# A change to a kernel

A Trainium2 kernel in raw Bass. Each change is traced through the code before it is run; then its result is given, and at the end why.

## The inputs

From the reference program:

~~~python
D_MODEL = 1024
BATCH = 1
SEQ = 256
DEPTH = 1
N_BRANCH = 4
BRANCH_W = D_MODEL // 4
HEAD_DIM = 64
POOL_WINDOWS = (2, 4, 8, 16)
POOL_GROUP = BRANCH_W // len(POOL_WINDOWS)
FOX_HEADS = BRANCH_W // HEAD_DIM
DSA_HEADS = BRANCH_W // HEAD_DIM
IDX_HEADS = 4
IDX_DIM = 64
DSA_TOPK = 256
CONV_W = 31
CONV_CH = BRANCH_W
N_GROUPS = 4
EXPERTS_PER_GROUP = 4
N_EXPERTS = N_GROUPS * EXPERTS_PER_GROUP
TOP_K_INNER = 2
D_FF_EXPERT = D_MODEL // 2
Q_BLOCK = 128
LN_EPS = 1e-5
NEG_INF = -1e30
DEEPNORM_ALPHA = (2.0 * DEPTH) ** 0.25
DEEPNORM_BETA = (8.0 * DEPTH) ** -0.25
SPLIT_SIZES = (
    BRANCH_W,
    FOX_HEADS * HEAD_DIM,
    FOX_HEADS * HEAD_DIM,
    FOX_HEADS * HEAD_DIM,
    FOX_HEADS,
    DSA_HEADS * HEAD_DIM,
    HEAD_DIM,
    HEAD_DIM,
    IDX_HEADS * IDX_DIM,
    IDX_DIM,
    IDX_HEADS,
    2 * CONV_CH,
    N_BRANCH * D_MODEL,
)
P_TOTAL = sum(SPLIT_SIZES)
kernel_name = "hybrid_pool_fox_dsa_conv_hmoe_deepnorm"
def setup_inputs(seed: int = 0) -> dict:
    key = jax.random.key(seed)
    ks = jax.random.split(key, 32)
    L, D = DEPTH, D_MODEL
    f32 = jnp.float32
    nrm = lambda k, shape, s: (jax.random.normal(k, shape, f32) * s)
    return {
        "x": nrm(ks[0], (BATCH, SEQ, D), 1.0),
        "ln_in_g": 1.0 + nrm(ks[1], (D,), 0.05),
        "ln_in_b": nrm(ks[2], (D,), 0.05),
        "w_in": nrm(ks[3], (L, D, P_TOTAL), D ** -0.5),
        "b_forget": 3.0 + nrm(ks[4], (L, FOX_HEADS), 0.5),
        "b_gate": nrm(ks[5], (L, N_BRANCH * D), 0.1),
        "pool_w": nrm(ks[6], (L, len(POOL_WINDOWS), POOL_GROUP, POOL_GROUP), POOL_GROUP ** -0.5),
        "pool_scale": 1.0 + nrm(ks[7], (L, BRANCH_W), 0.1),
        "conv_dw": nrm(ks[8], (L, CONV_W, CONV_CH), CONV_W ** -0.5),
        "conv_b": nrm(ks[9], (L, CONV_CH), 0.02),
        "conv_ln_g": 1.0 + nrm(ks[10], (L, CONV_CH), 0.05),
        "conv_ln_b": nrm(ks[11], (L, CONV_CH), 0.05),
        "w_branch": nrm(ks[12], (L, N_BRANCH, BRANCH_W, D), BRANCH_W ** -0.5),
        "w_out": nrm(ks[13], (L, D, D), D ** -0.5 * DEEPNORM_BETA),
        "ln1_g": 1.0 + nrm(ks[14], (L, D), 0.05),
        "ln1_b": nrm(ks[15], (L, D), 0.05),
        "router_g": nrm(ks[16], (L, D, N_GROUPS), D ** -0.5),
        "router_g_b": nrm(ks[17], (L, N_GROUPS), 0.01),
        "router_e": nrm(ks[18], (L, D, N_EXPERTS), D ** -0.5),
        "router_e_b": nrm(ks[19], (L, N_EXPERTS), 0.01),
        "expert_w_gate": nrm(ks[20], (L, N_EXPERTS, D, D_FF_EXPERT), D ** -0.5),
        "expert_w_up": nrm(ks[21], (L, N_EXPERTS, D, D_FF_EXPERT), D ** -0.5),
        "expert_w_down": nrm(ks[22], (L, N_EXPERTS, D_FF_EXPERT, D), D_FF_EXPERT ** -0.5 * DEEPNORM_BETA),
        "ln2_g": 1.0 + nrm(ks[23], (L, D), 0.05),
        "ln2_b": nrm(ks[24], (L, D), 0.05),
    }
def setup_inputs(seed=0):
    import zlib
    import numpy as np
    out = dict(_drawn_inputs(seed))
    spreads = {}
    factors = {'b_forget': 37.096,
     'b_gate': 3.403,
     'conv_b': 5.38,
     'conv_ln_g': 3.383,
     'conv_ln_b': 5.323,
     'router_g_b': 24.32,
     'router_e_b': 24.201}
    for name, (base, spread) in spreads.items():
        noise = np.random.default_rng([zlib.crc32(name.encode()), seed]).standard_normal(out[name].shape)
        drawn = base * np.exp(spread * noise) if base else spread * noise
        out[name] = __import__('jax').numpy.asarray(drawn.astype(out[name].dtype))
    for name, factor in factors.items():
        out[name] = (out[name] * factor).astype(out[name].dtype)
    return out
~~~

## The kernel

This version passes the check below. Parts that the changes do not touch are left out, as marked.

~~~python
import concourse.bass as bass
from concourse import mybir
from contextlib import ExitStack
def hybrid_trunk_kernel(nc: bass.Bass, a: dict, out: bass.AP):
    F32 = mybir.dt.float32
    I32 = mybir.dt.int32
    ALU = mybir.AluOpType
    ACT = mybir.ActivationFunctionType
    AX = mybir.AxisListType
    P = 128
    T, D = a["x"].shape[1], a["x"].shape[2]
    TB = T // P
    KC = D // P
    HALF = 512
# ... lines 15 to 20 left out
    NB = 4
    NG = a["router_g"].shape[2]
    NE = a["router_e"].shape[2]
    EPG = NE // NG
    DFF = a["expert_w_gate"].shape[3]
    FC = DFF // P
    PAIRS = NE // 2
    BODY = 4
    CAP = 64
# ... lines 30 to 33 left out
    TAKEN = -3e38
    EPS = 1e-5
# ... lines 36 to 49 left out
    e_gate = a["expert_w_gate"][0].rearrange("e (k p) f -> p e k f", p=P)
    e_up = a["expert_w_up"][0].rearrange("e (k p) f -> p e k f", p=P)
    e_down = a["expert_w_down"][0].rearrange("e (k p) d -> p e k d", p=P)
    out_v = out[0].rearrange("(t p) d -> p t d", p=P)
    vec_src, ROW, at = [], {}, 0
    for name, src in (("ln_in_g", a["ln_in_g"].rearrange("(c p) -> c p", p=P)),
                      ("ln_in_b", a["ln_in_b"].rearrange("(c p) -> c p", p=P)),
                      ("conv_dw", a["conv_dw"][0].rearrange("w (c p) -> (w c) p", p=P)),
                      ("pool_scale", a["pool_scale"][0].rearrange("(c p) -> c p", p=P)),
                      ("conv_b", a["conv_b"][0].rearrange("(c p) -> c p", p=P)),
                      ("conv_ln_g", a["conv_ln_g"][0].rearrange("(c p) -> c p", p=P)),
# ... lines 61 to 69 left out
    with ctx:
        def sb(name, shape, dt=F32):
            return ctx.enter_context(nc.sbuf_tensor(name, shape, dt))
        def sem(name):
            return ctx.enter_context(nc.semaphore(name))
        SLOTS = 6
        RING = 8
        ring = sb("ring", [P, RING, KC * HALF])
        gates = sb("gates", [P, 2, KC * HALF])
# ... lines 79 to 81 left out
        def early(part, shape, rows=P):
            n = 1
            for d in shape:
                n *= d
            at = place[part]
            place[part] += n
            assert place[part] <= (1 if part == 0 else 2) * KC * HALF
            v = (xflat if part == 3 else gflat)[0:rows, at:at + n]
            if len(shape) == 2:
                v = v.rearrange("p (a b) -> p a b", b=shape[1])
            if len(shape) == 3:
                v = v.rearrange("p (a b c) -> p a b c", b=shape[1], c=shape[2])
            return v
        hT = sb("hT", [P, KC, T])
        hn = sb("hn", [P, TB, D])
        work = sb("work", [P, TB, D])
        lnp = sb("lnp", [P, 2, D])
# ... lines 99 to 101 left out
        ident = sb("ident", [P, P])
        tri = sb("tri", [P, 3 * P])
# ... lines 104 to 108 left out
        desc4 = sb("desc4", [P, NG])
# ... lines 110 to 136 left out
        logit = [sb("logit0", [P, NH, P]), early(3, [NH, T])]
        alibi = sb("alibi", [P, NH, T])
        probT = early(3, [2, NH * P])
# ... lines 140 to 149 stand in the diff
        dispw = early(2, [TB, 2, CAP])
        comb = early(2, [TB * P])
        silu_g = early(2, [DFF])
        hexp = early(2, [DFF])
        hexT = early(2, [FC * P])
        yexp = early(2, [D])
        npass_f = sb("npass_f", [P, 8])
        npass_i = sb("npass_i", [P, 1], I32)
        acc = hn
        bank = ctx.enter_context(nc.psum_tensor("bank", [P, 8, HALF], F32))
# ... lines 160 to 166 left out
        s_slot = [sem(f"slot{i}_loaded") for i in range(RING)]
        s_lnp = sem("ln_params_loaded")
        s_bg = [sem(f"bgate{i}_loaded") for i in range(2)]
        s_wout = [sem(f"w_out{i}_loaded") for i in range(2)]
# ... lines 171 to 175 left out
        s_var = sem("row_variance_ready")
        s_std = sem("row_std_ready")
# ... lines 178 to 199 left out
        s_lg = sem("logits_ready")
# ... lines 201 to 216 left out
        s_mix = sem("branch_merged")
        s_mT = sem("merged_turned")
        s_mTo = sem("merged_turned_out")
        s_o = sem("output_projected")
        s_y1 = sem("residual_added")
        s_z1 = sem("layer1_normalised")
        s_zT = sem("layer1_turned")
        s_h1Ta = sem("layer1_turned_by_scalar")
        s_h1Td = sem("layer1_turned_by_vector")
        s_h1 = sem("layer1_output_ready")
        s_rt = sem("router_logits_in_psum")
        s_re = sem("router_exp_argument")
# ... lines 229 to 234 stand in the diff
        m_dispw = sem("weighted_dispatch_ready")
# ... lines 236 to 242 stand in the diff
        m_hT = sem("expert_hidden_turned")
# ... lines 244 to 249 stand in the diff
        m_c = sem("combined_in_psum")
        m_acc = sem("residual_sum_begun_or_added_to")
# ... lines 252 to 258 stand in the diff
        SLOT = {name: n % SLOTS for n, name in enumerate(FRONT)}
        LOAD = {name: n // SLOTS + 1 for n, name in enumerate(FRONT)}
        FIRST = [16 * sum(1 for n in range(len(FRONT)) if n % SLOTS == s) + {1: 32, 3: 16}.get(s, 0)
# ... lines 262 to 265 left out
        def loaded(eng, name):
            eng.wait_ge(s_slot[SLOT[name]], 16 * LOAD[name])
        IDXC, DSAC = BW + DH, BW + 2 * DH + 2 * NH
        USED = {"s_idx": (s_unit, 2), "s_dsa": (s_unit, 5), "s_fox": (s_unit, 7), "s_val": (s_unit, 9),
                "s_conv": (s_unit, 11)}
        USED.update({f"g{t}": (s_gate, 2 * t + 2) for t in range(8)})
        USED.update({f"wb{q}": (s_up, 8 * q + 8) for q in range(2)})
# ... lines 273 to 280 stand in the diff
                sp.dma_start(work[:, t, :], x_v[:, t, :]).then_inc(s_x[t], 16)
            sp.dma_start(slot("s_idx", IDXC), w_in[:, :, col["iq"]:col["iq"] + IDXC])\
                .then_inc(s_slot[0], 16)
            d = slot("s_dsa", DSAC)
            n = BW + 2 * DH
            sp.dma_start(d[:, :, 0:n], w_in[:, :, col["dq"]:col["dq"] + n]).then_inc(s_slot[1], 16)
            sp.dma_start(d[:, :, n:n + NH], w_in[:, :, col["iw"]:col["iw"] + NH]).then_inc(s_slot[1], 16)
            sp.dma_start(d[:, :, n + NH:n + 2 * NH], w_in[:, :, col["ff"]:col["ff"] + NH])\
                .then_inc(s_slot[1], 16)
            sp.dma_start(slot("s_fox"), w_in[:, :, col["fq"]:col["fq"] + 2 * BW]).then_inc(s_slot[2], 16)
# ... lines 291 to 295 left out
            for t in range(8):
                dq, n = divmod(t, NB)
                if t >= 2:
                    sp.wait_ge(s_gbias, t - 1)
                c = n * D + dq * HALF
                sp.dma_start(bgate[:, t % 2, :],
                             a["b_gate"][0][c:c + HALF].partition_broadcast(P)).then_inc(s_bg[t % 2], 16)
                slot_free(sp, 5 + t)
                c += col["gate"]
                sp.dma_start(slot(f"g{t}"), w_in[:, :, c:c + HALF]).then_inc(s_slot[SLOT[f"g{t}"]], 16)
            for dq in range(2):
# ... lines 307 to 314 stand in the diff
                if i == 4:
# ... lines 316 to 335 stand in the diff
            npass = sp.value_load(npass_i[0:1, 0:1], min_val=1, max_val=PASSES)
            with sp.If(npass > 1):
# ... lines 338 to 347 stand in the diff
            def link(ins):
                n[0] += 1
                ins.then_inc(s_pch, 1)
                pool.wait_ge(s_pch, n[0])
# ... lines 352 to 354 left out
            for r, src in vec_src[2:]:
                pool.dma_start(vrows[r:r + src.shape[0], :], src).then_inc(s_vr, 16)
# ... lines 357 to 393 left out
            for t in range(8):
                dq, nb = divmod(t, NB)
# ... lines 396 to 398 left out
                pool.tensor_tensor(g, g, bgate[:, t % 2, :].unsqueeze(1).broadcast_to([P, TB, HALF]),
                                   ALU.add).then_inc(s_gbias, 1)
            pool.wait_ge(s_lnp, 64)
# ... lines 402 to 407 stand in the diff
            def root(t):
# ... lines 409 to 418 stand in the diff
            for r, src in vec_src[:2]:
                act.dma_start(vrows[r:r + src.shape[0], :], src).then_inc(s_vin, 16)
            act.dma_start(bforget[:, :], a["b_forget"][0].partition_broadcast(P)).then_inc(s_bf, 16)
            act.dma_start(lnp[:, 0, :], a["ln_in_g"].partition_broadcast(P)).then_inc(s_lnp, 16)
            act.dma_start(lnp[:, 1, :], a["ln_in_b"].partition_broadcast(P)).then_inc(s_lnp, 16)
# ... lines 424 to 463 left out
            def exps(i):
# ... lines 465 to 467 left out
                for hh in range(NH):
                    last = act.activation(logit[b][:, hh, 0:n], logit[b][:, hh, 0:n], ACT.Exp,
                                          bias=smx[:, i // TB, b, 0, hh:hh + 1],
# ... lines 471 to 473 left out
            def turned(kc):
# ... lines 475 to 485 left out
            def gate_out(t, b):
                act.wait_ge(s_gate, 2 * t + b + 1)
                dq, nb = divmod(t, NB)
# ... lines 489 to 531 left out
            def sig(t):
                dq, nb = divmod(t, NB)
# ... lines 534 to 545 left out
            for c in range(2):
                last = act.activation(brT[:, 3, c, :], bank[:, 7, c * T:(c + 1) * T], ACT.Silu,
                                      bias=vcol[:, ROW["conv_ln_b"] + c:ROW["conv_ln_b"] + c + 1],
                                      scale=vcol[:, ROW["conv_ln_g"] + c:ROW["conv_ln_g"] + c + 1])
            last.then_inc(s_cbr, 1)
            act.wait_ge(s_hn, TB)
            act.dma_start(lnp[:, 0, :], a["ln1_g"][0].partition_broadcast(P)).then_inc(s_lnp, 16)
            act.dma_start(lnp[:, 1, :], a["ln1_b"][0].partition_broadcast(P)).then_inc(s_lnp, 16)
            for i in range(4):
                act.wait_ge(s_mT, i + 1)
                act.activation(hT[:, 2 * i:2 * i + 2, :],
# ... lines 557 to 585 stand in the diff
            pe.wait_ge(s_vin, 32)
            pe.transpose(bank[:, 4, 0:NIN], vrows[0:NIN, :], ident[0:NIN, 0:NIN]).then_inc(s_vT, 1)
            def turn_rows(ready, bk, done):
# ... lines 589 to 770 left out
            for c in range(2):
                for t in range(TB):
                    last = pe.transpose(bank[:, 7, c * T + t * P:c * T + (t + 1) * P],
                                        glu[:, t, c * P:(c + 1) * P], ident[:, :])
# ... lines 775 to 780 stand in the diff
                           16 * LOAD[f"wb{dq}"] + {1: 32, 3: 16}.get(SLOT[f"wb{dq}"], 0))
                w = slot(f"wb{dq}")
                for t in range(TB):
                    for n in range(NB):
# ... lines 785 to 788 left out
                        if i >= 4:
                            pe.wait_ge(s_mix, i - 3)
                        for kc in range(2):
                            last = pe.matmul(bank[:, i % 4, :], brT[:, n, kc, t * P:(t + 1) * P],
# ... lines 793 to 836 stand in the diff
                        last = pe.matmul(bank[:, 2 + k // 4, (k % 4) * P:(k % 4 + 1) * P],
# ... lines 838 to 845 stand in the diff
            pe.wait_ge(s_np, 1)
            npass = pe.value_load(npass_i[0:1, 0:1], min_val=1, max_val=PASSES)
# ... lines 848 to 869 stand in the diff
                        last = pe.transpose(bank[:, 7, t * P:(t + 1) * P],
# ... lines 871 to 899 stand in the diff
                                  yexp[:, half * HALF:(half + 1) * HALF], start=True, stop=True)\
                            .then_inc(m_c, 1)
        @block.vector
        def _(dve):
# ... lines 904 to 906 left out
                ins.then_inc(s_dch, 1)
                return n[0]
# ... lines 909 to 922 stand in the diff
                link(dve.reciprocal(mv[:, t, 4:5], mv[:, t, 3:4]))
            def normalise(t, src, dst):
                return dve.tensor_scalar(dst, src, mv[:, t, 0:1], mv[:, t, 4:5], ALU.subtract, ALU.mult)
# ... lines 926 to 928 left out
            for t in range(TB):
                inverse_std(t)
                normalise(t, work[:, t, :], work[:, t, :]).then_inc(s_z, 1)
# ... lines 932 to 934 left out
            def turned_rows(t, turned, bk, gain, bias, done):
                dve.wait_ge(turned, t + 1)
                for k in range(KC // 2, KC):
                    c = k - KC // 2
                    last = dve.tensor_scalar(hT[:, k, t * P:(t + 1) * P],
                                             bank[:, bk + 2 * t + 1, c * P:(c + 1) * P],
                                             vcol[:, ROW[gain] + k:ROW[gain] + k + 1],
                                             vcol[:, ROW[bias] + k:ROW[bias] + k + 1], ALU.mult, ALU.add)
                last.then_inc(done, 1)
# ... lines 944 to 1031 left out
            done = [0, 0]
            def tap(taps):
                for j in taps:
                    for c in range(2):
                        w = vcol[:, ROW["conv_dw"] + 2 * j + c:ROW["conv_dw"] + 2 * j + c + 1]
                        src = hpad[:, c, j:j + T]
# ... lines 1038 to 1067 left out
            src = poolv
            for g, w in enumerate(WINDOWS):
# ... lines 1070 to 1075 left out
                src = dst
# ... lines 1077 to 1089 left out
            for dq in range(2):
                g = gates[:, dq, :].rearrange("p (t n c) -> p t n c", t=TB, n=NB)
                for t in range(TB):
# ... lines 1093 to 1095 left out
                    for nb in range(NB):
# ... lines 1097 to 1100 left out
                        if nb:
                            link(ins)
                            dve.tensor_tensor(o, o, tmp[:, nb % 2, :], ALU.add).then_inc(s_mix, 1)
                        else:
                            ins.then_inc(s_mix, 1)
                        i += 1
                        dve.wait_ge(s_mix, i)
            dve.wait_ge(s_mT, 4)
            def residual(t, j):
                dve.wait_ge(s_o, 2 * j + t + 1)
# ... lines 1111 to 1166 stand in the diff
            slots = slot_no[:, :].unsqueeze(1).broadcast_to([P, 2, CAP])
            def dispatch(it):
                for t in range(TB):
# ... lines 1170 to 1173 left out
            def pass_ranks(q):
                for t in range(TB):
                    last = dve.tensor_scalar(rankp[:, q * PAIRS:(q + 1) * PAIRS, t, :],
                                             R[14][:, t].rearrange("p (i e) -> p i e", e=2),
                                             -1.0 - CAP * q, None, ALU.add)
# ... lines 1179 to 1186 stand in the diff
            link(dve.tensor_reduce(npass_f[:, PASSES:PASSES + 1], npass_f[:, 0:PASSES], AX.X, ALU.add))
            dve.tensor_copy(npass_i[:, :], npass_f[:, PASSES:PASSES + 1]).then_inc(s_np, 1)
            dve.memset(rankp[:, PASSES * PAIRS], -1.0)
# ... lines 1190 to 1207 left out
            with dve.Fori(0, dve.snap(npass * PAIRS)) as it:
# ... lines 1209 to 1214 left out
                dve.wait_ge(m_dispw, it + 1)
                dve.wait_ge(m_xg, it + 1)
                dispatch(it + 1)
                dve.wait_ge(m_u, it + 1)
                dve.wait_ge(m_silu, it + 1)
                dve.tensor_tensor(hexp[:, :], silu_g[:, :], bank[:, 1, :], ALU.mult).then_inc(m_h, 1)
                dve.wait_ge(m_cT, it + 1)
# ... lines 1222 to 1234 stand in the diff
            dve.wait_ge(m_acc, dve.snap(npass * (4 * PAIRS) + 1))
# ... lines 1236 to 1246 stand in the diff
def kernel(**inputs):
    import numpy as _np
    import concourse.bacc as _bacc
# ... lines 1250 to 1263 left out
~~~

## The check

Each version is built for the chip and then run in the instruction-level simulator with its race detector on. The run must end, and the outputs must be finite and agree with the reference within bounds. A version can fail by a data race, a semaphore race, a deadlock, NaN or inf, wrong values, a read of memory that it has not written, or a refusal by the build. The simulator fills memory that was never written with NaN and refuses most reads of bytes that still belong to an earlier tile.

## Change 1, to the kernel above

~~~diff
--- before.py
+++ after.py
@@ -140,10 +140,12 @@
         tmp = probT
         smx = sb("smx", [P, 2, TB, 3, NH])
         stats = sb("stats", [P, TB, 2, 6])
-        mv = sb("mv", [P, TB, 5])
+        mv = sb("mv", [P, TB, 6])
         lg = early(2, [TB, NG + NE])
         xg = early(2, [KC, P])
         rt = early(2, [16, TB, NE])
+        rq = early(2, [5, TB * (NG + NE)])
+        rv = early(2, [3, TB * (NG + 1)])
         rankp = early(2, [PASSES * PAIRS + 1, TB, 2])
         wpair = early(2, [PASSES * PAIRS, TB, 2])
         disp = early(2, [TB, 2, CAP])
@@ -229,6 +231,7 @@
         s_rex = sem("router_exp_done")
         s_mask = sem("expert_mask_ready")
         s_rank = sem("ranks_in_psum")
+        s_tot = sem("expert_totals_in_psum")
         s_tab = sem("tables_ready")
         s_np = sem("passes_known")
         m_disp = sem("dispatch_ready")
@@ -236,7 +239,10 @@
         m_xg = sem("tokens_gathered")
         m_xga = sem("gathered_out_by_scalar")
         m_xgd = sem("gathered_out_by_vector")
+        m_xg0 = sem("tokens_gathered_first_chunks")
+        m_g0 = sem("expert_gate_first_chunks_used")
         m_g = sem("expert_gate_in_psum")
+        m_u0 = sem("expert_up_first_chunks_used")
         m_u = sem("expert_up_in_psum")
         m_silu = sem("expert_silu_done")
         m_h = sem("expert_hidden_ready")
@@ -244,6 +250,7 @@
         m_hTo = sem("expert_hidden_turned_out")
         m_cT = sem("combine_turned")
         m_cTo = sem("combine_turned_out")
+        m_y0 = sem("expert_output_first_half_in_psum")
         m_y = sem("expert_output_in_psum")
         m_ya = sem("expert_output_out_by_scalar")
         m_yd = sem("expert_output_out_by_vector")
@@ -252,7 +259,10 @@
         s_dch = sem("vector_chain")
         s_pch = sem("gpsimd_chain")
         s_ach = sem("scalar_chain")
+        s_shift = sem("last_mean_over_std_ready")
+        s_zlast = sem("last_half_block_normalised")
         s_fin = sem("output_rows_ready")
+        s_fin2 = sem("last_half_block_ready")
         s_out = sem("output_stored")
         block = ctx.enter_context(nc.Block())
         FRONT = ["s_idx", "s_dsa", "s_fox", "s_val", "s_conv"] + [f"g{t}" for t in range(8)] + ["wb0", "wb1"]
@@ -273,8 +283,18 @@
         def slot_free(eng, n):
             if n >= SLOTS:
                 eng.wait_ge(*USED[FRONT[n - SLOTS]])
-        def expert_slot(s, n):
-            return ring[:, s, :].rearrange("p (k n) -> p k n", n=n)
+        def expert_slot(s):
+            return ring[:, s, :].rearrange("p (e k n) -> p e k n", e=2, n=HALF)
+        def expert_part(pair, part):
+            e, h = slice(2 * pair, 2 * pair + 2), part % 2
+            if part < 4:
+                return (e_gate, e_up)[part // 2][:, e, h * FC:(h + 1) * FC, :]
+            return e_down[:, e, :, h * HALF:(h + 1) * HALF]
+        PART_USED = (m_g0, m_g, m_u0, m_u, m_y0, m_y)
+        def load_part(eng, s, pair, part):
+            src = expert_part(pair, part)
+            for e in range(2):
+                eng.dma_start(expert_slot(s)[:, e], src[:, e]).then_inc(s_slot[s], 8 * 2)
         @block.sync
         def _(sp):
             for t in range(TB):
@@ -307,8 +327,6 @@
                 slot_free(sp, 13 + dq)
                 sp.dma_start(slot(f"wb{dq}"), w_br[:, :, dq * HALF:(dq + 1) * HALF])\
                     .then_inc(s_slot[SLOT[f"wb{dq}"]], 16)
-            sources = [e_gate[:, 0], e_gate[:, 1], e_up[:, 0], e_up[:, 1], e_down[:, 0], e_down[:, 1]]
-            widths = [DFF, DFF, DFF, DFF, D, D]
             order = [(len(FRONT) + i) % SLOTS for i in range(SLOTS)]
             for i, s in enumerate(order):
                 slot_free(sp, len(FRONT) + i)
@@ -316,20 +334,18 @@
                     sp.wait_ge(s_mix, 4 * NB // 2)
                     sp.dma_start(gates[:, 0, :].rearrange("p (k n) -> p k n", n=HALF),
                                  w_out[:, :, 0:HALF]).then_inc(s_wout[0], 16)
-                sp.dma_start(expert_slot(s, widths[s]), sources[s]).then_inc(s_slot[s], 16)
+                load_part(sp, s, 0, s)
             sp.wait_ge(s_mix, 4 * NB)
             sp.dma_start(gates[:, 1, :].rearrange("p (k n) -> p k n", n=HALF),
                          w_out[:, :, HALF:D]).then_inc(s_wout[1], 16)
             for e in range(RING - SLOTS):
-                sp.dma_start(expert_slot(SLOTS + e, DFF), e_gate[:, 2 + e]).then_inc(s_slot[SLOTS + e], 16)
+                load_part(sp, SLOTS + e, 1, e)
             def load_pairs(body, half, first):
                 for n in range(first, BODY * 6):
                     pair, part = divmod(n, 6)
                     before, bpart = divmod(n - RING + BODY * 6, 6)
-                    sp.wait_ge((m_g, m_u, m_y)[bpart // 2], body * BODY + before - BODY + 1)
-                    src, w = ((e_gate, DFF), (e_up, DFF), (e_down, D))[part // 2]
-                    e = 2 * (half * BODY + pair) + part % 2
-                    sp.dma_start(expert_slot(n % RING, w), src[:, e]).then_inc(s_slot[n % RING], 16)
+                    sp.wait_ge(PART_USED[bpart], body * BODY + before - BODY + 1)
+                    load_part(sp, n % RING, half * BODY + pair, part)
             load_pairs(0, 0, RING)
             load_pairs(1, 1, 0)
             sp.wait_ge(s_np, 1)
@@ -338,10 +354,13 @@
                 with sp.Fori(1, npass) as again:
                     for half in range(2):
                         load_pairs(sp.snap(again * 2 + half), half, 0)
-            for t in range(TB):
-                sp.wait_ge(s_fin, t + 1)
-                sp.dma_start(out_v[:, t, :], work[:, t, :]).then_inc(s_out, 16)
-            sp.wait_ge(s_out, 16 * TB)
+            sp.wait_ge(s_fin, 1)
+            sp.dma_start(out_v[:, 0, :], work[:, 0, :]).then_inc(s_out, 16)
+            sp.wait_ge(s_fin, 2)
+            sp.dma_start(out_v[:, 1, 0:HALF], work[:, 1, 0:HALF]).then_inc(s_out, 16)
+            sp.wait_ge(s_fin2, 1)
+            sp.dma_start(out_v[:, 1, HALF:D], work[:, 1, HALF:D]).then_inc(s_out, 16)
+            sp.wait_ge(s_out, 16 * 3)
         @block.gpsimd
         def _(pool):
             n = [0]
@@ -402,6 +421,11 @@
             for t in range(TB):
                 pool.wait_ge(s_zT, t + 1)
                 affine(t, work, s_h1)
+            pool.wait_ge(s_lnp, 96)
+            pool.wait_ge(s_zlast, 1)
+            o = work[:, 1, HALF:D]
+            link(pool.tensor_tensor(o, o, lnp[:, 0, HALF:D], ALU.mult))
+            pool.tensor_tensor(o, o, lnp[:, 1, HALF:D], ALU.add).then_inc(s_fin2, 1)
         @block.scalar
         def _(act):
             nln = [0]
@@ -409,10 +433,12 @@
                 nln[0] += 1
                 act.wait_ge(s_var, nln[0])
                 act.activation(mv[:, t, 3:4], mv[:, t, 2:3], ACT.Sqrt).then_inc(s_std, 1)
-            def turned_rows(t, turned, bk, gain, bias, done):
+            def turned_rows(t, turned, bk, gain, bias, done, k0=0):
                 act.wait_ge(turned, t + 1)
-                for k in range(KC // 2):
-                    last = act.activation(hT[:, k, t * P:(t + 1) * P], bank[:, bk + 2 * t, k * P:(k + 1) * P],
+                for k in range(k0, k0 + KC // 2):
+                    c = k - k0
+                    last = act.activation(hT[:, k, t * P:(t + 1) * P],
+                                          bank[:, bk + 2 * t + k0 // (KC // 2), c * P:(c + 1) * P],
                                           ACT.Identity, bias=vcol[:, ROW[bias] + k:ROW[bias] + k + 1],
                                           scale=vcol[:, ROW[gain] + k:ROW[gain] + k + 1])
                 last.then_inc(done, 1)
@@ -557,29 +583,33 @@
                                bank[:, 4 + i % 2, :].rearrange("p (c t) -> p c t", c=2), ACT.Copy)\
                     .then_inc(s_mTo, 1)
             root(0)
+            turned_rows(0, s_zT, 4, "ln1_g", "ln1_b", s_h1Ta)
             root(1)
-            for t in range(TB):
-                turned_rows(t, s_zT, 4, "ln1_g", "ln1_b", s_h1Ta)
+            turned_rows(0, s_zT, 4, "ln1_g", "ln1_b", s_h1Ta, KC // 2)
+            turned_rows(1, s_zT, 4, "ln1_g", "ln1_b", s_h1Ta)
             act.wait_ge(s_re, 1)
-            act.activation(rt[:, 8, :, 0:NG + 1], rt[:, 7, :, 0:NG + 1], ACT.Exp).then_inc(s_rex, 1)
+            act.activation(rt[:, 8, :, 0:2 * NG + 1], rt[:, 7, :, 0:2 * NG + 1], ACT.Exp).then_inc(s_rex, 1)
             act.wait_ge(s_h1, TB)
             act.dma_start(lnp[:, 0, :], a["ln2_g"][0].partition_broadcast(P)).then_inc(s_lnp, 16)
             act.dma_start(lnp[:, 1, :], a["ln2_b"][0].partition_broadcast(P)).then_inc(s_lnp, 16)
             act.wait_ge(s_np, 1)
             npass = act.value_load(npass_i[0:1, 0:1], min_val=1, max_val=PASSES)
-            act.wait_ge(m_xg, 1)
+            act.wait_ge(m_xg0, 1)
             act.activation(xg[:, 0:KC // 2, :].rearrange("p k s -> p (k s)"), bank[:, 2, :], ACT.Copy)\
                 .then_inc(m_xga, 1)
             with act.Fori(0, act.snap(npass * PAIRS)) as it:
                 act.wait_ge(m_g, it + 1)
                 act.activation(silu_g[:, :], bank[:, 0, :], ACT.Silu).then_inc(m_silu, 1)
+                act.wait_ge(m_xg0, it + 2)
+                act.activation(xg[:, 0:KC // 2, :].rearrange("p k s -> p (k s)"), bank[:, 2, :], ACT.Copy)\
+                    .then_inc(m_xga, 1)
                 act.wait_ge(m_y, it + 1)
                 act.activation(yexp[:, HALF:D], bank[:, 6, :], ACT.Copy).then_inc(m_ya, 1)
-                act.wait_ge(m_xg, it + 2)
-                act.activation(xg[:, 0:KC // 2, :].rearrange("p k s -> p (k s)"), bank[:, 2, :], ACT.Copy)\
-                    .then_inc(m_xga, 1)
             root(0)
             root(1)
+            act.wait_ge(s_shift, 1)
+            act.activation(work[:, 1, HALF:D], acc[:, 1, HALF:D], ACT.Identity, bias=mv[:, 1, 5:6],
+                           scale=mv[:, 1, 4:5]).then_inc(s_zlast, 1)
         @block.tensor
         def _(pe):
             pe.wait_ge(s_idf, 1)
@@ -775,6 +805,29 @@
             last.then_inc(s_czT, 1)
             pe.wait_ge(s_att, 2)
             pe.wait_ge(s_poolo, 1)
+            def turn_merged(i):
+                pe.wait_ge(s_mix, 8 * (i // 2 + 1))
+                if i < 2:
+                    pe.wait_ge(s_lg, 4)
+                else:
+                    pe.wait_ge(s_mTo, i - 1)
+                for kk in range(2):
+                    for t in range(TB):
+                        k = 2 * i + kk
+                        last = pe.transpose(bank[:, 4 + i % 2, kk * T + t * P:kk * T + (t + 1) * P],
+                                            work[:, t, k * P:(k + 1) * P], ident[:, :])
+                last.then_inc(s_mT, 1)
+            def out_part(j, t, k0, k1):
+                if k0 == 0:
+                    pe.wait_ge(s_mix, 13 + 2 * t + j)
+                w = gates[:, j, :].rearrange("p (k n) -> p k n", n=HALF)
+                for k in range(k0, k1):
+                    if k % 2 == 0:
+                        pe.wait_ge(s_mTo, k // 2 + 1)
+                    last = pe.matmul(bank[:, 2 * t + j, :], hT[:, k, t * P:(t + 1) * P], w[:, k, :],
+                                     start=(k == 0), stop=(k == KC - 1))
+                if k1 == KC:
+                    last.then_inc(s_o, 1)
             i = 0
             for dq in range(2):
                 pe.wait_ge(s_slot[SLOT[f"wb{dq}"]],
@@ -793,44 +846,38 @@
                                              w[:, 2 * n + kc, :], start=(kc == 0), stop=(kc == 1))
                         last.then_inc(s_up, 1)
                         i += 1
-            for i in range(4):
-                pe.wait_ge(s_mix, 8 * (i // 2 + 1))
-                if i < 2:
-                    pe.wait_ge(s_lg, 4)
-                else:
-                    pe.wait_ge(s_mTo, i - 1)
-                for kk in range(2):
-                    for t in range(TB):
-                        k = 2 * i + kk
-                        last = pe.transpose(bank[:, 4 + i % 2, kk * T + t * P:kk * T + (t + 1) * P],
-                                            work[:, t, k * P:(k + 1) * P], ident[:, :])
-                last.then_inc(s_mT, 1)
-            pe.wait_ge(s_mTo, 4)
-            for j in range(2):
-                pe.wait_ge(s_wout[j], 16)
-                w = gates[:, j, :].rearrange("p (k n) -> p k n", n=HALF)
-                for t in range(TB):
-                    for k in range(KC):
-                        last = pe.matmul(bank[:, 2 * t + j, :], hT[:, k, t * P:(t + 1) * P], w[:, k, :],
-                                         start=(k == 0), stop=(k == KC - 1))
-                    last.then_inc(s_o, 1)
+                    if dq == 1 and t == 0:
+                        turn_merged(0)
+                        turn_merged(1)
+            pe.wait_ge(s_wout[0], 16)
+            out_part(0, 0, 0, KC // 2)
+            turn_merged(2)
+            out_part(0, 1, 0, KC // 2)
+            turn_merged(3)
+            for t in range(TB):
+                out_part(0, t, KC // 2, KC)
+            pe.wait_ge(s_wout[1], 16)
+            for t in range(TB):
+                out_part(1, t, 0, KC)
             turn_rows(s_z1, 4, s_zT)
             for t in range(TB):
-                pe.wait_ge(s_h1Ta, t + 1)
-                pe.wait_ge(s_h1Td, t + 1)
+                pe.wait_ge(s_h1Ta, t + 2)
+                if t:
+                    pe.wait_ge(s_h1Td, 1)
                 for k in range(KC):
                     last = pe.matmul(bank[:, 0, t * 32:t * 32 + NG + NE], hT[:, k, t * P:(t + 1) * P],
                                      rw[:, k, :], start=(k == 0), stop=(k == KC - 1))
             last.then_inc(s_rt, 1)
             pe.wait_ge(s_mask, 1)
-            mask = [rt[:, 12, t, :] for t in range(TB)]
-            o = bank[:, 1, 0:3 * NE]
-            pe.matmul(o[:, 0:NE], tri[:, P:2 * P], mask[0], start=True, stop=True)
-            pe.matmul(o[:, NE:2 * NE], tri[:, 2 * P:3 * P], mask[0], start=True, stop=False)
-            pe.matmul(o[:, NE:2 * NE], tri[:, P:2 * P], mask[1], start=False, stop=True)
-            pe.matmul(o[:, 2 * NE:3 * NE], tri[:, 2 * P:3 * P], mask[0], start=True, stop=False)
-            pe.matmul(o[:, 2 * NE:3 * NE], tri[:, 2 * P:3 * P], mask[1], start=False, stop=True)\
+            mask = rt[:, 12, :, :]
+            o = bank[:, 1, 0:TB * NE]
+            pe.matmul(o[:, 0:TB * NE], tri[:, P:2 * P], mask.rearrange("p t e -> p (t e)"),
+                      start=True, stop=False)
+            pe.matmul(o[:, NE:2 * NE], tri[:, 2 * P:3 * P], mask[:, 0, :], start=False, stop=True)\
                 .then_inc(s_rank, 1)
+            pe.matmul(bank[:, 7, 0:NE], tri[:, 2 * P:3 * P], mask[:, 0, :], start=True, stop=False)
+            pe.matmul(bank[:, 7, 0:NE], tri[:, 2 * P:3 * P], mask[:, 1, :], start=False, stop=True)\
+                .then_inc(s_tot, 1)
             def gather(chunks):
                 for k in chunks:
                     for t in range(TB):
@@ -838,8 +885,10 @@
                                          work[:, t, k * P:(k + 1) * P],
                                          disp[:, t].rearrange("p e s -> p (e s)"),
                                          start=(t == 0), stop=(t == TB - 1))
-                if k == KC - 1:
-                    last.then_inc(m_xg, 1)
+                    if k == KC // 2 - 1:
+                        last.then_inc(m_xg0, 1)
+                    if k == KC - 1:
+                        last.then_inc(m_xg, 1)
             pe.wait_ge(m_disp, 1)
             pe.wait_ge(s_h1, TB)
             gather(range(KC))
@@ -848,22 +897,24 @@
             with pe.Fori(0, pe.snap(npass * (PAIRS // BODY))) as body:
                 for j in range(BODY):
                     it = body * BODY + j
-                    def weights(part, n):
+                    def weights(part):
                         load = 6 * j + part
                         s = load % RING
                         each = BODY * 6 // RING
-                        pe.wait_ge(s_slot[s], body * (16 * each) + FIRST[s] + 16 * (load // RING + 1))
-                        return expert_slot(s, n)
+                        pe.wait_ge(s_slot[s], body * (32 * each) + FIRST[s] + 32 * (load // RING + 1))
+                        return expert_slot(s)
                     pe.wait_ge(m_xga, it + 1)
-                    pe.wait_ge(m_xgd, it + 1)
-                    for first, bk, done in ((0, 0, m_g), (2, 1, m_u)):
-                        w = [weights(first + e, DFF) for e in range(2)]
-                        for k in range(KC):
+                    for part in range(4):
+                        if part == 1:
+                            pe.wait_ge(m_xgd, it + 1)
+                        h = part % 2
+                        w = weights(part)
+                        for k in range(FC):
                             for e in range(2):
-                                last = pe.matmul(bank[CAP * e:CAP * e + CAP, bk, :],
-                                                 xg[:, k, CAP * e:CAP * e + CAP], w[e][:, k, :],
-                                                 start=(k == 0), stop=(k == KC - 1))
-                        last.then_inc(done, 1)
+                                last = pe.matmul(bank[CAP * e:CAP * e + CAP, part // 2, :],
+                                                 xg[:, FC * h + k, CAP * e:CAP * e + CAP], w[:, e, k, :],
+                                                 start=(h == 0 and k == 0), stop=(h == 1 and k == FC - 1))
+                        last.then_inc(PART_USED[part], 1)
                     pe.wait_ge(m_dispw, it + 1)
                     pe.wait_ge(m_acc, it * 4 + 1)
                     for t in range(TB):
@@ -871,29 +922,29 @@
                                             dispw[:, t].rearrange("p e s -> p (e s)"), ident[:, :])
                     last.then_inc(m_cT, 1)
                     pe.wait_ge(m_disp, it + 2)
-                    gather(range(0, 2))
+                    gather(range(0, 3))
                     pe.wait_ge(m_h, it + 1)
                     for f in range(FC):
                         last = pe.transpose(bank[:, 4, f * P:(f + 1) * P], hexp[:, f * P:(f + 1) * P],
                                             ident[:, :])
                     last.then_inc(m_hT, 1)
-                    gather(range(2, 4))
+                    gather(range(3, KC))
                     pe.wait_ge(m_hTo, it + 1)
-                    w = [weights(4 + e, D) for e in range(2)]
                     for half in range(2):
+                        w = weights(4 + half)
                         for f in range(FC):
                             for e in range(2):
                                 last = pe.matmul(bank[CAP * e:CAP * e + CAP, 5 + half, :],
                                                  hexT[:, f * P + CAP * e:f * P + CAP * e + CAP],
-                                                 w[e][:, f, half * HALF:(half + 1) * HALF],
-                                                 start=(f == 0), stop=(f == FC - 1))
-                    last.then_inc(m_y, 1)
-                    gather(range(4, KC))
+                                                 w[:, e, f, :], start=(f == 0), stop=(f == FC - 1))
+                        last.then_inc(PART_USED[4 + half], 1)
                     pe.wait_ge(m_cTo, it + 1)
-                    pe.wait_ge(m_yd, it + 1)
-                    pe.wait_ge(m_ya, it + 1)
                     for i in range(4):
-                        t, half = divmod(i, 2)
+                        half, t = divmod(i, 2)
+                        if i == 0:
+                            pe.wait_ge(m_yd, it + 1)
+                        if i == 2:
+                            pe.wait_ge(m_ya, it + 1)
                         if i >= 2:
                             pe.wait_ge(m_acc, it * 4 + i)
                         pe.matmul(bank[:, 7 if i % 2 == 0 else 4, :], comb[:, t * P:(t + 1) * P],
@@ -909,14 +960,18 @@
             def link(ins):
                 dve.wait_ge(s_dch, chain(ins))
             nln = [0]
+            def half_stats(t, src, i):
+                link(dve.bn_stats(stats[:, t, i, :], src))
+            def row_var(t, parts):
+                link(dve.bn_aggr(mv[:, t, 0:2], stats[:, t, 0:parts, :]))
+                dve.tensor_scalar(mv[:, t, 2:3], mv[:, t, 1:2], EPS, None, ALU.add).then_inc(s_var, 1)
             def row_stats(t, src, width):
                 parts = (width + HALF - 1) // HALF
                 for i in range(parts):
                     w = width // parts
                     last = dve.bn_stats(stats[:, t, i, :], src[:, i * w:(i + 1) * w])
                 link(last)
-                link(dve.bn_aggr(mv[:, t, 0:2], stats[:, t, 0:parts, :]))
-                dve.tensor_scalar(mv[:, t, 2:3], mv[:, t, 1:2], EPS, None, ALU.add).then_inc(s_var, 1)
+                row_var(t, parts)
             def inverse_std(t):
                 nln[0] += 1
                 dve.wait_ge(s_std, nln[0])
@@ -1111,56 +1166,48 @@
                 c = slice(j * HALF, (j + 1) * HALF)
                 link(dve.scalar_tensor_tensor(out=work[:, t, c], in0=hn[:, t, c], scalar=ALPHA,
                                               in1=bank[:, 2 * t + j, :], op0=ALU.mult, op1=ALU.add))
-            residual(0, 0)
-            residual(1, 0)
+            for t in range(TB):
+                residual(t, 0)
+                half_stats(t, work[:, t, 0:HALF], 0)
             for t in range(TB):
                 residual(t, 1)
-                row_stats(t, work[:, t, :], D)
+                half_stats(t, work[:, t, HALF:D], 1)
+                row_var(t, 2)
                 inverse_std(t)
                 normalise(t, work[:, t, :], work[:, t, :]).then_inc(s_z1, 1)
-            for t in range(TB):
-                turned_rows(t, s_zT, 4, "ln1_g", "ln1_b", s_h1Td)
+            turned_rows(1, s_zT, 4, "ln1_g", "ln1_b", s_h1Td)
             dve.wait_ge(s_rt, 1)
             R = [rt[:, i] for i in range(16)]
             link(dve.tensor_tensor(lg, bank[:, 0, 0:TB * 32].rearrange("p (t n) -> p t n", t=TB)[:, :, 0:NG + NE],
                                    rbias[:, :].unsqueeze(1).broadcast_to([P, TB, NG + NE]), ALU.add))
-            order = desc4[:, :].unsqueeze(1).broadcast_to([P, TB, NG])
+            assert NG == EPG
+            NR = NG + 1
+            rows = TB * NR
+            order = desc4[:, :].unsqueeze(1).broadcast_to([P, rows, EPG])
             def first_max(v, val, hot, s):
                 link(dve.tensor_reduce(val, v, AX.X, ALU.max))
-                link(dve.tensor_tensor(s, v, val.unsqueeze(2).broadcast_to([P, TB, NG]), ALU.is_equal))
+                link(dve.tensor_tensor(s, v, val.unsqueeze(2).broadcast_to([P, rows, EPG]), ALU.is_equal))
                 link(dve.tensor_tensor(s, s, order, ALU.mult))
-                link(dve.tensor_reduce(R[15][:, :, 0], s, AX.X, ALU.max))
-                link(dve.tensor_tensor(hot, s, R[15][:, :, 0:1].broadcast_to([P, TB, NG]), ALU.is_equal))
-            gmax, hotg, le = R[0][:, :, 0], R[1][:, :, 0:NG], R[3][:, :, 0:EPG]
-            first_max(lg[:, :, 0:NG], gmax, hotg, R[2][:, :, 0:NG])
+                link(dve.tensor_reduce(rv[:, 2, :], s, AX.X, ALU.max))
+                link(dve.tensor_tensor(hot, s, rv[:, 2, :].unsqueeze(2).broadcast_to([P, rows, EPG]),
+                                       ALU.is_equal))
+            quads = [rq[:, i, :].rearrange("p (r j) -> p r j", j=EPG) for i in range(5)]
+            v1 = lg.rearrange("p t (r j) -> p (t r) j", j=EPG)
+            v2, hot1, hot2, s4, chosen = quads
+            def by_group(q):
+                return q.rearrange("p (t r) j -> p t r j", t=TB)[:, :, 1:NR, :]
+            first_max(v1, rv[:, 0, :], hot1, s4)
+            link(dve.scalar_tensor_tensor(out=v2, in0=hot1, scalar=TAKEN, in1=v1, op0=ALU.mult, op1=ALU.add))
+            first_max(v2, rv[:, 1, :], hot2, s4)
+            hotg4 = hot1.rearrange("p (t r) j -> p t r j", t=TB)[:, :, 0, :].unsqueeze(3)\
+                .broadcast_to([P, TB, NG, EPG])
+            link(dve.tensor_tensor(chosen, hot1, hot2, ALU.add))
+            dve.tensor_tensor(R[12].rearrange("p t (g j) -> p t g j", g=NG), hotg4, by_group(chosen),
+                              ALU.mult).then_inc(s_mask, 1)
+            top = rv[:, :, :].rearrange("p i (t r) -> p i t r", t=TB)
             link(dve.tensor_tensor(R[7][:, :, 0:NG], lg[:, :, 0:NG],
-                                   R[0][:, :, 0:1].broadcast_to([P, TB, NG]), ALU.subtract))
-            hotg4 = hotg.unsqueeze(3).broadcast_to([P, TB, NG, EPG])
-            prod = R[2].rearrange("p t (g j) -> p t g j", g=NG)
-            link(dve.tensor_tensor(prod, lg[:, :, NG:].rearrange("p t (g j) -> p t g j", g=NG), hotg4, ALU.mult))
-            link(dve.tensor_reduce(le, R[2].rearrange("p t (g j) -> p t j g", g=NG), AX.X, ALU.add))
-            hot1, hot2 = R[4][:, :, 0:EPG], R[5][:, :, 0:EPG]
-            first_max(le, R[0][:, :, 1], hot1, R[6][:, :, 0:EPG])
-            link(dve.scalar_tensor_tensor(out=R[6][:, :, 4:8], in0=hot1, scalar=TAKEN, in1=le,
-                                          op0=ALU.mult, op1=ALU.add))
-            first_max(R[6][:, :, 4:8], R[0][:, :, 2], hot2, R[6][:, :, 0:EPG])
-            dve.tensor_tensor(R[7][:, :, NG:NG + 1], R[0][:, :, 2:3], R[0][:, :, 1:2], ALU.subtract)\
-                .then_inc(s_re, 1)
-            link(dve.tensor_tensor(R[9][:, :, 0:EPG], hot1, hot2, ALU.add))
-            dve.tensor_tensor(R[12].rearrange("p t (g j) -> p t g j", g=NG), hotg4,
-                              R[9][:, :, 0:EPG].unsqueeze(2).broadcast_to([P, TB, NG, EPG]), ALU.mult)\
-                .then_inc(s_mask, 1)
-            dve.wait_ge(s_rex, 1)
-            link(dve.tensor_reduce(R[10][:, :, 0], R[8][:, :, 0:NG], AX.X, ALU.add))
-            link(dve.tensor_scalar(R[10][:, :, 1], R[8][:, :, NG], 1.0, None, ALU.add))
-            link(dve.reciprocal(R[10][:, :, 2:4], R[10][:, :, 0:2]))
-            link(dve.tensor_tensor(R[10][:, :, 4], R[10][:, :, 2], R[10][:, :, 3], ALU.mult))
-            link(dve.tensor_tensor(R[10][:, :, 5], R[10][:, :, 4], R[8][:, :, NG], ALU.mult))
-            link(dve.tensor_tensor(R[11][:, :, 0:EPG], hot1, R[10][:, :, 4:5].broadcast_to([P, TB, EPG]), ALU.mult))
-            link(dve.tensor_tensor(R[11][:, :, 4:8], hot2, R[10][:, :, 5:6].broadcast_to([P, TB, EPG]), ALU.mult))
-            link(dve.tensor_tensor(R[11][:, :, 0:EPG], R[11][:, :, 0:EPG], R[11][:, :, 4:8], ALU.add))
-            link(dve.tensor_tensor(R[13].rearrange("p t (g j) -> p t g j", g=NG), hotg4,
-                                   R[11][:, :, 0:EPG].unsqueeze(2).broadcast_to([P, TB, NG, EPG]), ALU.mult))
+                                   top[:, 0, :, 0:1].broadcast_to([P, TB, NG]), ALU.subtract))
+            dve.tensor_tensor(R[7][:, :, NG:NG + NR], top[:, 1], top[:, 0], ALU.subtract).then_inc(s_re, 1)
             dve.wait_ge(s_rank, 1)
             ranks = bank[:, 1, 0:2 * NE].rearrange("p (t e) -> p t e", t=TB)
             link(dve.tensor_tensor(R[14], ranks, R[12], ALU.mult))
@@ -1179,8 +1226,23 @@
                 return last
             link(pass_ranks(0))
             dispatch(0)
+            dve.wait_ge(s_rex, 1)
+            e2 = R[8][:, :, NG + 1:NG + NR]
+            link(dve.tensor_reduce(R[10][:, :, 0], R[8][:, :, 0:NG], AX.X, ALU.add))
+            link(dve.tensor_scalar(R[10][:, :, 1:NR], e2, 1.0, None, ALU.add))
+            link(dve.reciprocal(R[10][:, :, 0:NR], R[10][:, :, 0:NR]))
+            link(dve.tensor_tensor(R[9][:, :, 0:NG], R[10][:, :, 1:NR],
+                                   R[10][:, :, 0:1].broadcast_to([P, TB, NG]), ALU.mult))
+            link(dve.tensor_tensor(R[9][:, :, NG:2 * NG], R[9][:, :, 0:NG], e2, ALU.mult))
+            for hot, c in ((hot1, 0), (hot2, NG)):
+                link(dve.tensor_tensor(by_group(hot), by_group(hot), R[9][:, :, c:c + NG].unsqueeze(3)
+                                       .broadcast_to([P, TB, NG, EPG]), ALU.mult))
+            link(dve.tensor_tensor(by_group(hot1), by_group(hot1), by_group(hot2), ALU.add))
+            link(dve.tensor_tensor(R[13].rearrange("p t (g j) -> p t g j", g=NG), hotg4, by_group(hot1),
+                                   ALU.mult))
             dve.memset(npass_f[:, 0:1], 1.0)
-            link(dve.tensor_reduce(npass_f[:, 6:7], bank[:, 1, 2 * NE:3 * NE], AX.X, ALU.max))
+            dve.wait_ge(s_tot, 1)
+            link(dve.tensor_reduce(npass_f[:, 6:7], bank[:, 7, 0:NE], AX.X, ALU.max))
             for q in range(1, PASSES):
                 last = dve.tensor_scalar(npass_f[:, q:q + 1], npass_f[:, 6:7], CAP * q + 0.5, None, ALU.is_gt)
             link(last)
@@ -1222,13 +1284,13 @@
                 dve.tensor_copy(comb[:, :], bank[:, 7, 0:TB * P]).then_inc(m_cTo, 1)
                 dve.wait_ge(m_hT, it + 1)
                 dve.tensor_copy(hexT[:, :], bank[:, 4, :]).then_inc(m_hTo, 1)
-                dve.wait_ge(m_y, it + 1)
-                dve.tensor_copy(yexp[:, 0:HALF], bank[:, 5, :]).then_inc(m_yd, 1)
                 dve.wait_ge(m_xg, it + 2)
                 gathered()
+                dve.wait_ge(m_y0, it + 1)
+                dve.tensor_copy(yexp[:, 0:HALF], bank[:, 5, :]).then_inc(m_yd, 1)
                 dve.wait_ge(m_acc, it * 4 + 1)
                 for i in range(4):
-                    t, half = divmod(i, 2)
+                    half, t = divmod(i, 2)
                     dve.wait_ge(m_c, it * 4 + i + 1)
                     o = acc[:, t, half * HALF:(half + 1) * HALF]
                     dve.tensor_tensor(o, o, bank[:, 7 if i % 2 == 0 else 4, :], ALU.add).then_inc(m_acc, 1)
@@ -1236,11 +1298,17 @@
             dve.wait_ge(s_lnp, 96)
             for t in range(TB):
                 row_stats(t, acc[:, t, :], D)
-                inverse_std(t)
-                link(dve.scalar_tensor_tensor(out=work[:, t, :], in0=acc[:, t, :], scalar=mv[:, t, 0:1],
-                                              in1=lnp[:, 0, :], op0=ALU.subtract, op1=ALU.mult))
-                dve.scalar_tensor_tensor(out=work[:, t, :], in0=work[:, t, :], scalar=mv[:, t, 4:5],
-                                         in1=lnp[:, 1, :], op0=ALU.mult, op1=ALU.add).then_inc(s_fin, 1)
+            def scaled(t, c):
+                link(dve.scalar_tensor_tensor(out=work[:, t, c], in0=acc[:, t, c], scalar=mv[:, t, 0:1],
+                                              in1=lnp[:, 0, c], op0=ALU.subtract, op1=ALU.mult))
+                dve.scalar_tensor_tensor(out=work[:, t, c], in0=work[:, t, c], scalar=mv[:, t, 4:5],
+                                         in1=lnp[:, 1, c], op0=ALU.mult, op1=ALU.add).then_inc(s_fin, 1)
+            inverse_std(1)
+            dve.tensor_scalar(mv[:, 1, 5:6], mv[:, 1, 0:1], mv[:, 1, 4:5], -1.0, ALU.mult, ALU.mult)\
+                .then_inc(s_shift, 1)
+            inverse_std(0)
+            scaled(0, slice(0, D))
+            scaled(1, slice(0, HALF))
 _INS = ["x", "ln_in_g", "ln_in_b", "w_in", "b_forget", "b_gate", "pool_w", "pool_scale", "conv_dw", "conv_b",
         "conv_ln_g", "conv_ln_b", "w_branch", "w_out", "ln1_g", "ln1_b", "router_g", "router_g_b",
         "router_e", "router_e_b", "expert_w_gate", "expert_w_up", "expert_w_down", "ln2_g", "ln2_b"]
~~~

### Trace

1. Hunks in order.
 - Allocation: `mv` grows to 6 columns; new early(2) parts `rq` and `rv`.
 - Semaphores: `s_tot`, `m_xg0`, `m_g0`, `m_u0`, `m_y0`, `s_shift`, `s_zlast`, `s_fin2`.
 - Sync: a ring slot now holds half of K (or half of D) for both experts, as two DMAs of 16; the output goes in three stores.
 - GpSimd: affine of the last half block.
 - Scalar: `turned_rows` gets `k0`; exp is wider; the loop order changes; the final Identity.
 - Tensor: `turn_merged`/`out_part` interleave; router waits; ranks in bank 1, totals in bank 7; gather chunks; the expert loop.
 - Vector: split statistics, router over 10 rows, late gate weights, combine order, tail.

2. Space. Per partition `rq` is 5*2*20 = 200 floats and `rv` 3*2*5 = 30, in a region asserted at 2*4096 floats. Printed part-2 users: lg 40, xg 1024, rt 512, rankp and wpair about 4*(PASSES*8)*2, disp, dispw 256 each, comb 256, silu_g, hexp, hexT 512 each, yexp 1024. PASSES is probably 4 for 256 tokens at CAP 64, so rankp 132 and wpair 128. The sum is 40+1024+512+230+132+128+512+256+1536+1024 = 5394. It fits in 8192 unless hidden parts are large. `mv` grows 8 bytes.
 Part 2 lies over `gates`, by `gflat`, if its start is 0. The new parts shift those after `rt`: do any get written while w_out is still being read? Everything is written after `s_rt`, which follows the output projection on the in-order tensor queue. That closes the aliasing of `rq`.

3. Slot counts. FIRST[s] is the front total. Loads for slot s: n = 6*pair+part, slot n%8. Part s of pair 0 goes to slot s; `order` is (15+i)%6 = 3,4,5,0,1,2, so each slot gets part s. Slots 6, 7 get pair 1 parts 0 and 1, with n = 6, 7. Each body has 24 loads, 3 per slot, 32 each: `body*(32*each)+FIRST+32*(load//8+1)`. The first wait is FIRST+32, both DMAs. Loads on one slot do not overlap, because the next waits for use. FIRST for slots 6, 7 comes from a range of SLOTS in a cut line; the indexing is unchanged. Is the `slot_free` guard for i=4 affected? It still precedes each load.

4. Use waits. For n=8 (pair 1, part 2) before = 0, from divmod(24,6) = (4,0): `PART_USED[0]` = m_g0 >= body*4+4-4+1 = 1. For n=0 of body 1: divmod(16,6) = (2,4): m_y0 >= 4+2-4+1 = 3, which is pair 2 part 4, load 16, slot 0. Correct. n=23: 39 -> (6,3), m_u >= 4b+3, load 15, slot 7. Correct. Each PART_USED semaphore gets one increment per pair. Shapes: `expert_slot` is [P,2,4,512]; `expert_part` for gate is `e_gate[:, e, h*4:(h+1)*4, :]`, [P,2,4,512]; down is FC=4 by 512. `src[:, e]` is 3-D. The last prefetch: load_pairs(0) covers n=8..23, load_pairs(1) pairs 4..7. Fine.

5. Gather and xg. Pre-loop: gather all gives m_xg0=1, m_xg=1. Scalar copies the first half from bank 2 (m_xga=1), and vector copies bank 3. In trip it, parts 0/1 use xg chunks 0..3 and 4..7: part 1's h=1 uses 4..7, and waits m_xgd. Part 2 uses 0..3 again, part 3 4..7. Gather of the next writes bank 2 from chunk 0 after m_xga >= it+1, which the tensor queue has waited. Scalar's copy to xg[0:4] waits m_xg0 it+2, raised at chunk 3, in `gather(range(3,KC))`, after all four parts in order. Bank 3 likewise after m_xgd.
 Does chunk 3 sit in bank 2, k//4 = 0? Yes; the scalar reads bank 2 while tensor writes bank 3. No conflict.
 `start=(t==0)` per chunk clears bits of the whole bank, but each chunk's group is finished before the next.

6. Scalar loop order: m_g -> silu, m_xg0 it+2 -> copy, m_y -> yexp upper. Tensor raises m_xg0 only after waiting m_h, which needs silu. Then m_hTo from vector. Vector order: dispw, m_xg it+1, dispatch(it+1) (m_disp it+2), m_u, m_silu, hexp, m_cT, comb, m_hT, hexT, m_xg it+2, gathered, m_y0, yexp, m_acc, m_c. Tensor raises m_xg before m_hTo wait, so no cycle. Is silu_g overwritten while vector reads? m_g it+2 comes after m_xgd it+2, which vector issues after the hexp multiply; the part-1 matmul waits m_xgd. Closed. Bank 0 is rewritten by part 0 of the next trip: part 0 waits m_xga it+2, which scalar issues after its silu in queue order; completion of silu was also awaited through m_h. Bank 1 part 2 follows m_h.

7. Bank 5/6 and yexp. y0 in bank 5 raised before the second half in bank 6; vector reads 5 while tensor writes 6. Next trip's bank 5 write follows m_yd. Combine: i=0 half 0, t 0 waits m_yd; bank 7 after m_cTo; i=1 bank 4, after m_hTo; i=2 waits m_ya and m_acc >= 4it+2. m_acc starts at 1 before trip 0 (residual begun), then i=0 add makes 4it+2: bank 7 free. i=3 waits 4it+3: bank 4 free. The next cT on bank 7 waits m_acc it*4+1 for new it = 4it+5: all added. Bank 4 hT also. yexp[0:512] overwritten by vector after its own m_c waits of all four; the upper half by scalar, after m_y, next trip, and tensor program order places combine matmuls before. Good.

8. Merge interleave. `turn_merged(0)` after t=0 of dq 1: i = 12 done, waits s_mix >= 8. Chunk columns k=0..3 belong to dq 0, both t, s_mix 8. Fine. Banks 4, 5 need s_lg 4, same. `turn_merged(2)` waits s_mix 16 and s_mTo 1; bank 4 read by copy 1. Needs k=4,5. Scalar copies are sequential with s_mT i+1. hT is written by scalar at s_mT 1, earlier than before: are hT readers done? Readers are tensor front matmuls, including gates and all preceding projection, in order ahead on the tensor queue. Scalar's earlier program lines must complete before; they include nothing after s_mT. Bank 0..3: `out_part(0,0)` writes bank 0, waits s_mix 13: the branch item i=12 has been read (i%4 = 0). out_part(0,1) uses bank 2, s_mix 15: item 14, bank 2. j=1: t 0 bank 1 s_mix 14, t 1 bank 3 s_mix 16. Right. But s_wout[0] for gates[:,0]: sp waits s_mix 16/2 = 8 before loading; gates dq 0 is read by vector before 8. Good.
 Accumulation: out_part(0,0,0..4) opens bank 0, then bank 2, transposes in 4/5; separate banks. k waits s_mTo k//2+1: 4 -> 3. s_o order: (0,t0)=1,(0,t1)=2,(1,t0)=3,(1,t1)=4; residual waits 2j+t+1. Matches. No cycle: turn_merged(2)'s s_mix 16 is raised by vector, whose s_up and s_gsig waits are met earlier in the tensor and scalar queues, and vector waits `s_mT` 4 later.

9. Residual writes `work` while the transposes read it: vector waits s_mT 4 first. `half_stats(t,...,0)` uses linked results. Then `turn_rows(s_z1,4,s_zT)` into banks 4..7, needing s_mTo, passed. Scalar turns t=0 k0=0 bank 4, then root(1), then k0=4: bank 4+0+1 = 5, then t=1 bank 6; vector t=1 bank 7. root(1) needs s_var of t=1; vector raises it without waiting for scalar's turn. inverse_std(0) precedes and waits root(0). s_zT 1 needs z1 of t 0. No cycle. s_h1Ta: 1 after first, 2 after both of t 0, 3 after t 1. Router waits t+2: 2, 3. s_h1Td 1. hT overwritten from s_zT 1: readers out_part all done earlier in queue. Fine.

10. Router. v1 is lg [P,2,20] as 10 rows of 4: row 0 group logits. lg is contiguous, merging is legal. first_max's val [P,10] and `val.unsqueeze(2).broadcast_to`. desc4 [P,4] broadcast. v2 = hot1*TAKEN+v1: -3e38 finite. chosen = hot1+hot2; by_group takes rows 1..4 per t. hotg4 is row 0 of hot1. Mask for selected group. R[7][...,0:4] = lg - max; 4:9 = second minus first over five rows. R[7] width NE=16. exp over 0:9; e2 is columns 5..8, rows 1..4: NG+1 to NG+NR = 9. Right. Is the R[7] subtract ordered before s_re? It is linked. gate denominators: R[10][0] sum, 1..4 = 1+exp. Reciprocal in place 0:5. R[9] 0:4 and 4:8. hot1's by_group scaled, hotg4 rows 0 untouched. R[12] read hot1 and `chosen` earlier; ordering of the unlinked s_mask multiply before the in-place write on hot1: later linked chain waits follow it, and s_rank implies s_mask completion. R[13] is used by wpair; is that before this? The dispatch weights `dispw` follow in the loop; pass_ranks reads R[14]; wpair lines are cut, after line 1189 presumably.

11. Ranks in PSUM. Matmul 1: [P,32] start; matmul 2 adds to columns 16..31, start False: bits set, accumulates. Formerly triangle plus all-ones; same value. Totals in bank 7, free after z1 transposes? Bank 7 was read by vector turned_rows t=1, before s_rt; closed by s_mask. Bank 7 next is written by cT after m_dispw, later than vector's s_tot read, provided m_dispw comes from vector after it in the cut loop prologue; m_acc begins later too. Broadcast 4-D operands: [P,2,4,4] with strides; by_group in-place. Legal.

12. `gather(range(KC))` waits m_disp 1, from dispatch(0) now, unaffected by R[13]. `dispatch(0)` before s_rex; scalar's exp needs only s_re. No cycle.

13. Tail. row_stats(0), row_stats(1) raise s_var; scalar root(0), root(1) each write mv[t,3]. Vector `inverse_std(1)` is called first: nln increments to the next value, so it waits s_std for root(0) only, while it reads mv[:,1,3:4], written by root(1). The helper is `nln[0] += 1; dve.wait_ge(s_std, nln[0])`: earlier calls, input norm 2, layer 1 norm 2, possibly others in cut lines; say N. First call waits N+1, satisfied by root(0). Is `mv[:,1,3:4]` then unordered? root order is `root(0)` then `root(1)` on scalar, both incrementing s_std by one. So reciprocal of mv[1,3] can run before Sqrt for t=1 completes. At that address mv still holds layer 1's std, so no NaN. Could a cut line or a swapped scalar order close it? The scalar lines print `root(0)`, `root(1)` unchanged; nothing in the hunk swaps them. root waits `s_var, nln` also.

14. Recheck of the lines in `inverse_std`: `link(dve.reciprocal(mv[:, t, 4:5], mv[:, t, 3:4]))` with wait `s_std >= nln`. Counting is symmetric between scalar and vector, each by call. Vector's call 1 of the tail is for t=1, scalar's is for t=0. After root(0) increments, scalar's root(1) is still running, or waiting on s_var, when vector passes. Vector's row_stats(1) is much longer than root(0), so s_std N+1 may already be met when vector reaches it, and root(1) starts only on s_var from the last row_stats instruction. Vector's reciprocal then goes at once, in parallel with the Sqrt write. Nothing orders them, on every schedule.

15. Remaining: `s_zlast` affine on GpSimd waits s_lnp 96; the scalar writes work[1,512:] which gather last read in the loop's tail; scalar's s_shift follows vector. Fine.

16. Ranking: the unordered read of `mv[:, 1, 3:4]` against scalar's Sqrt is certain for the race detector, and would also give a stale deviation. Step 13 is a data race; wrong values would be the consequence. The forecast is a data race reported on `mv`.

Verdict before the run: it fails with a data race (chance of passing: 4 in 100).

### Result

The version failed with a data race.

~~~text
RaceCondition: Single-core race (core 0)
WRITE(mv) without proper synchronization with prior op READ(mv) which is DVE instruction #418, but this WRITE is only synchronized with DVE instructions through #417.
Prior Instruction I-2599 : DVE Reciprocal wait:S[row_std_ready]>=7 out=[dt.float32@mv_set+10:[[12, 128], [1, 1]]] in=[dt.float32@mv_set+9:[[12, 128], [1, 1]]]  update:S[vector_chain]++1
Current Instruction I-768 : ACT Activation wait:S[row_variance_ready]>=8 out=[dt.float32@mv_set+9:[[12, 128], [1, 1]]] in=[dt.float32@mv_set+8:[[12, 128], [1, 1]], 0, 1, 0] func=ActivationFunctionType.Sqrt  update:S[row_std_ready]++1
  F
~~~

## Trying a fix

Step 13 found it: `inverse_std(1)`, called first, waits `row_std_ready` >= 7, which `root(0)` supplies. Its Reciprocal reads `mv` offset 9 (6 + 3, t = 1); `root(1)`, the Sqrt waiting `row_variance_ready` >= 8, writes that offset. Vector must take the roots in Scalar's order.

~~~diff
--- before.py
+++ after.py
@@ -1304,8 +1304,8 @@
                 dve.scalar_tensor_tensor(out=work[:, t, c], in0=work[:, t, c], scalar=mv[:, t, 4:5],
                                          in1=lnp[:, 1, c], op0=ALU.mult, op1=ALU.add).then_inc(s_fin, 1)
+            inverse_std(0)
             inverse_std(1)
             dve.tensor_scalar(mv[:, 1, 5:6], mv[:, 1, 0:1], mv[:, 1, 4:5], -1.0, ALU.mult, ALU.mult)\
                 .then_inc(s_shift, 1)
-            inverse_std(0)
             scaled(0, slice(0, D))
             scaled(1, slice(0, HALF))
~~~

With the calls swapped, block 0 waits for 7 and block 1 for 8, so each reciprocal follows its own Sqrt. `s_shift` still follows the linked reciprocal of block 1. No count, space or wait cycle changes, since both roots need only `s_var`. What remains is a second fault hidden in the last half block, or wrong values in the reworked router, which the run had not yet compared. Chance of passing: 88 in 100.

The patched version passed the check.

The run confirms the swap: the race on `mv` is gone, and the version, which was not run on a chip, passes with the rest of the change in place; no hunk was tested alone. The patch cures the fault. It gives up only the early place of row block 1: the reciprocal for block 0 now precedes `s_shift`. The try's "must" is too strict: the reciprocal of block 1 needs a wait that counts `root(1)`, so the old order with a wait for 8 there would serve too (not run). The other printed calls already go by rising `t`, so none needs mending.

## Why change 1 failed

The deciding rule is in the code: a wait for n counts the first n increments, whichever row blocks they belong to. Before the change, one loop called `inverse_std(t)` per row in the order of `root(0)`, `root(1)`. The Trainium skill's architecture page says engines run in parallel and synchronise only through semaphores. A chip could therefore take the reciprocal of an old deviation and give wrong rows (not run).

The trace in hindsight. Step 13 decided it, and steps 14 and 16 carried it to a race on `mv`. The cause is the real one. The message settles its open count: N is 6, since the wait is for 7.

Step 4 is false in "before = 0, from divmod(24,6) = (4,0)": `before` is 4, and the wait value 1 that it reaches is right. Step 3 is wrong that FIRST for slots 6 and 7 comes from "a range of SLOTS": that range ends at 5, while `FIRST[s]` is read for `s` up to 7, so the cut line must give those two entries in another way.

Step 2 guessed PASSES as 4, step 3 left FIRST for slots 6 and 7 to a cut line, step 10 left `wpair` to cut lines, and step 11 rested on cut lines for the later write of bank 7. The patched version keeps those places and passes the simulator. No second fault was named, and none showed.

To carry over. When a change reorders the calls of a helper that waits on a running count, or the increments that it counts, match each call's count with the producer's call order on the other engine, and check that the count waited for includes the increment of the row block being read. A count that also takes in later increments is safe as long as none of those increments needs work that stands behind the wait: `inverse_std(0)`, called second, waited for 8 and so covered `root(0)`.
